# Two-layer block of attention, Fourier mixing and bidirectional mLSTM with modulated normalisation

A Trainium2 kernel in raw Bass, and a series of changes to it. Each change is traced through the code, then its result is given.

The kernel normalises and modulates 128-row tiles of the input, projects them, runs attention and a Fourier mix in the first layer and a bidirectional mLSTM scan in the second, and closes each layer with a gated output projection. In the projections, matmul operands are split into a high part and a low part, and `split_mm` adds three products in PSUM. A phase is built from blocks with one instruction stream per engine; most streams loop with `Fori` over pairs of tiles, and `p` picks one of two buffer slots. Within a phase, semaphores carry the order between engines: a producer raises one when it completes, and a consumer waits for a count computed from the tile number. `m.end()` frees a phase's buffers and clears its semaphores between all-engine barriers.

## The inputs

The reference program's inputs, by name, type and shape:

~~~text
x: float32 [1, 2048, 1024]
c: float32 [1, 1024]
ctx: float32 [1, 256, 1024]
c_ctx: float32 [1024]
ada_w: float32 [2, 1024, 3072]
ada_b: float32 [2, 3072]
post_ln_gain: float32 [2, 1024]
post_ln_bias: float32 [2, 1024]
even_w_in: float32 [1, 1024, 2560]
even_q_gain: float32 [1, 64]
even_k_gain: float32 [1, 64]
even_f_gain: float32 [1, 4, 64]
even_w_fmix: float32 [1, 4, 64, 64]
even_w_out: float32 [1, 1024, 1024]
odd_w_in: float32 [1, 1024, 5136]
odd_gate_bias: float32 [1, 16]
odd_w_out: float32 [1, 1024, 1024]
~~~

## The kernel

This version passes the check below. Parts that the changes do not touch are left out, as marked.

~~~python
from contextlib import ExitStack
import numpy as np
import concourse.bass as bass
from concourse import mybir
F32 = mybir.dt.float32
F32R = mybir.dt.float32r
ALU = mybir.AluOpType
ACT = mybir.ActivationFunctionType
AX = mybir.AxisListType
P = 128
D = 1024
KD = D // P
SEQ, CTX = 2048, 256
T = SEQ + CTX
NT = T // P
CT = CTX // P
LT = SEQ // P
GRID_W = 64
HD = 64
NQ, NKV = 12, 4
QPK = NQ // NKV
QW, KVW, FW = NQ * HD, NKV * HD, 256
MH, MD = 4, 256
W0_COLS = 2560
W1_COLS = 5 * D
CH = 512
EPS = 1e-6
ALPHA = 4.0 ** 0.25
MASKED = 1e30
C_QK, C_V, C_U, C_GATE = 0, QW + KVW, QW + 2 * KVW, QW + 2 * KVW + FW
C1_K, C1_V, C1_Q, C1_O, C1_Z = (i * D for i in range(5))
NR = 36
DIR_ROW = (0, 32)
PARTS = ((0, 10), (10, 8))
class Memory:
    def __init__(self, nc):
        self.nc, self.stack, self.all, self.sems = nc, ExitStack(), ExitStack(), []
    def sb(self, name, shape, dt=F32):
        return self.stack.enter_context(self.nc.sbuf_tensor(name, shape, dt))
    def ps(self, name, shape=(P, 512)):
        return self.stack.enter_context(self.nc.psum_tensor(name, list(shape), F32))
    def sem(self, name, count=None):
        new = [self.nc.alloc_semaphore(name if count is None else f"{name}{i}") for i in range(count or 1)]
        self.sems += new
        return new[0] if count is None else new
# ... lines 46 to 48 left out
    def end(self):
        self.stack.close()
        self.stack = ExitStack()
        if self.sems:
            self.nc.all_engine_barrier()
            self.nc.clear_and_free_semaphores(self.sems)
            self.nc.all_engine_barrier()
            self.sems = []
# ... lines 57 to 59 left out
    def did(self, ins):
        ins.then_inc(self.sem, 1)
        self.n += 1
    def wait(self):
        self.eng.wait_ge(self.sem, self.base + self.n)
def modulation(nc, m, a, s, keep):
# ... lines 66 to 81 left out
    NCH = 6
# ... lines 83 to 91 left out
    PER_LAYER = 6
    with nc.Block() as block:
        @block.sync
        def _(sp):
            sp.dma_start(ct[:], a["c_cols"]).then_inc(small, 16)
            sp.dma_start(bcol[:], a["ada_b_cols"]).then_inc(small, 16)
            for l in range(2):
                sp.dma_start(brow[:, l, :], a["ada_b"][l:l + 1, 2 * D:3 * D].broadcast_to([P, D])).then_inc(small, 16)
            for n in range(2 * NCH):
                l, c = n // NCH, n % NCH
                if n >= 2:
                    sp.wait_ge(*used[n - 2])
                sp.dma_start(wbuf[:, n % 2], a["ada_w"][l, :, c * CH:(c + 1) * CH].rearrange("(k p) n -> p k n", p=P)).then_inc(w_ld[n % 2], 16)
        @block.scalar
        def _(act):
            act.wait_ge(small, 64)
            nc.scalar.activation(sil[:], ct[:], ACT.Silu).then_inc(silu_done, 1)
            for n, (l, src, h) in enumerate(rows):
                act.wait_ge(row_done, n + 1)
                act.dma_start(s["gates"][l * 2 + src, :, h * CH:(h + 1) * CH], gate[:, n, :]).then_inc(st, 16)
            act.wait_ge(st, 16 * len(rows))
        @block.vector
        def _(dve):
# ... lines 115 to 118 left out
            for l in range(2):
# ... lines 120 to 125 left out
                for which in range(2):
                    v = cols[:, l, 8 * which:8 * which + 8, :]
                    nc.vector.tensor_copy(keep["mod"][:, l, which, CT:NT, :], v[:, :, 0].unsqueeze(1).broadcast_to([P, LT, KD])).then_inc(col_done, 1)
                    nc.vector.tensor_copy(keep["mod"][:, l, which, 0:CT, :], v[:, :, 1].unsqueeze(1).broadcast_to([P, CT, KD])).then_inc(col_done, 1)
                for h in range(2):
                    for src in range(2 - l):
                        dve.wait_ge(row_mm, nr + 1)
                        nc.vector.tensor_tensor(gate[:, nr, :], prow[nr % 2][:], brow[:, l, h * CH:(h + 1) * CH], ALU.add).then_inc(row_done, 1)
                        nr += 1
        @block.tensor
# ... lines 136 to 159 left out
def normalised(nc, m, layer, x_src, mod, h_hi, h_lo, first, count, ident):
    tag = f"ln{layer}{first}_"
    x = m.sb(tag + "x", [P, 2, D])
    xn = m.sb(tag + "xn", [P, 2, D])
    hf = m.sb(tag + "h", [P, 2, KD, P])
    stats = m.sb(tag + "stats", [P, 2, 2, 6])
    mv = m.sb(tag + "mv", [P, 2, 2])
    rstd = m.sb(tag + "rstd", [P, 2, 1])
    mcol = m.sb(tag + "mcol", [P, 2, 2, KD])
    half, eps = m.sb(tag + "half", [P, 1]), m.sb(tag + "eps", [P, 1])
    tp = [m.ps(tag + f"tp{i}", (P, 2, 512)) for i in range(2)]
    x_ld, x_used = m.sem(tag + "x_ld", 2), m.sem(tag + "x_used", 2)
    chain, var_done, rstd_done = m.sem(tag + "chain"), m.sem(tag + "var"), m.sem(tag + "rstd_done")
    tr_done, hf_done = m.sem(tag + "tr", 2), m.sem(tag + "hf", 2)
    hi_done, lo_done, ready = m.sem(tag + "hi", 2), m.sem(tag + "lo", 2), m.sem(tag + "ready")
    K = 3 + KD - 1
    with nc.Block() as block:
        @block.sync
        def _(sp):
            with sp.Fori(0, count // 2) as v:
                for p in range(2):
                    sp.wait_ge(x_used[p], v)
                    sp.dma_start(x[:, p, :], x_src[bass.ds((2 * v + p + first) * P, P), :]).then_inc(x_ld[p], 16)
        @block.vector
        def _(dve):
            with dve.Fori(0, count // 2) as v:
                for p in range(2):
                    base = (2 * v + p) * K
                    c = Steps(dve, chain, base)
                    dve.wait_ge(x_ld[p], 16 * v + 16)
                    for h in range(2):
                        c.did(nc.vector.bn_stats(stats[:, p, h, :], x[:, p, h * 512:(h + 1) * 512]))
                    c.wait()
                    c.did(nc.vector.tensor_copy(mcol[:, p], mod[:, layer, :, 2 * v + p + first, :]))
                    nc.vector.bn_aggr(mv[:, p, :], stats[:, p].rearrange("p a b -> p (a b)")).then_inc(var_done, 1)
                    dve.wait_ge(rstd_done, 2 * v + p + 1)
                    dve.wait_ge(tr_done[p], v)
                    nc.vector.tensor_scalar(xn[:, p, :], x[:, p, :], mv[:, p, 0:1], rstd[:, p, :], ALU.subtract, ALU.mult).then_inc(x_used[p], 1)
                    c.wait()
                    dve.wait_ge(tr_done[p], v + 1)
                    dve.wait_ge(lo_done[p], v)
                    for k in range(KD):
                        ins = nc.vector.tensor_scalar(hf[:, p, k, :], tp[p][:, k // 4, (k % 4) * P:(k % 4 + 1) * P],
                                                      mcol[:, p, 1, k:k + 1], mcol[:, p, 0, k:k + 1], ALU.mult, ALU.add)
                        if k < KD - 1:
                            c.did(ins)
                        else:
                            ins.then_inc(hf_done[p], 1)
                    assert c.n == K, c.n
        @block.gpsimd
        def _(pool):
            nc.gpsimd.memset(half[:], -0.5).then_inc(ready, 1)
            nc.gpsimd.memset(eps[:], EPS).then_inc(ready, 1)
            pool.wait_ge(ready, 2)
            with pool.Fori(0, count // 2) as v:
                for p in range(2):
                    n = 2 * v + p
                    pool.wait_ge(var_done, n + 1)
                    nc.gpsimd.tensor_tensor(rstd[:, p, :], mv[:, p, 1:2], eps[:], ALU.add).then_inc(ready, 1)
                    pool.wait_ge(ready, n + 3)
                    nc.gpsimd.tensor_tensor(rstd[:, p, :], rstd[:, p, :], half[:], ALU.pow).then_inc(rstd_done, 1)
                    pool.wait_ge(hi_done[p], v + 1)
                    nc.gpsimd.tensor_tensor(h_lo[:, :, n, :], hf[:, p], h_hi[:, :, n, :].bitcast(F32), ALU.subtract).then_inc(lo_done[p], 1)
        @block.scalar
        def _(act):
            with act.Fori(0, count // 2) as v:
                for p in range(2):
                    act.wait_ge(hf_done[p], v + 1)
                    nc.scalar.activation(h_hi[:, :, 2 * v + p, :], hf[:, p], ACT.Copy).then_inc(hi_done[p], 1)
        @block.tensor
        def _(pe):
            with pe.Fori(0, count // 2) as v:
                for p in range(2):
                    pe.wait_ge(x_used[p], v + 1)
                    pe.wait_ge(hf_done[p], v)
                    for k in range(KD):
                        tr = nc.tensor.transpose(tp[p][:, k // 4, (k % 4) * P:(k % 4 + 1) * P], xn[:, p, k * P:(k + 1) * P], ident[:])
                    tr.then_inc(tr_done[p], 1)
def split_mm(nc, out, s_hi, s_lo, m_hi, m_lo, start, stop):
    nc.tensor.matmul(out, s_hi, m_hi, start=start, stop=False)
    nc.tensor.matmul(out, s_hi, m_lo, start=False, stop=False)
    return nc.tensor.matmul(out, s_lo, m_hi, start=False, stop=stop)
def projected(nc, m, tag, w_src, out, h_hi, h_lo, wbuf, chunks, first, tiles, gates=None):
    wst, whi, wlo = wbuf
    nt = len(tiles)
    NS = nt // 2
# ... lines 246 to 251 left out
    if gates is not None:
# ... lines 253 to 255 left out
        spans = [(t0, min(4, nt - t0)) for t0 in range(0, nt, 4)]
    def over_chunks(eng, body):
        with eng.Fori(0, nch // 2) as v:
            for p in range(2):
# ... lines 260 to 262 left out
    with nc.Block() as block:
        @block.sync
        def _(sp):
            def store(c, v, p):
                for j in range(nt):
                    q = j % NS
                    sp.wait_ge(out_done[q], 2 * c + j // NS + 1)
                    sp.dma_start(out[(first + tiles[j]) * P:(first + tiles[j] + 1) * P, bass.ds((c + c0) * CH, CH)], stage[:, q, :]).then_inc(stored[q], 16)
            over_chunks(sp, store)
            for q in range(NS):
                sp.wait_ge(stored[q], 16 * 2 * nch)
        @block.scalar
        def _(act):
            if gates is not None:
                act.dma_start(wg[:], wg_src).then_inc(g_ld, 16)
                act.dma_start(gbias[:], gbias_src).then_inc(g_ld, 16)
            def load(c, v, p):
                act.wait_ge(lo_done, c)
                act.dma_start(wst[:], w_src[:, bass.ds((c + c0) * CH, CH)].rearrange("(k p) n -> p k n", p=P)).then_inc(w_ld, 16)
                act.wait_ge(w_ld, 16 * c + 16)
                act.wait_ge(used[p], v)
                nc.scalar.activation(whi[:, p], wst[:], ACT.Copy).then_inc(hi_done, 1)
            over_chunks(act, load)
        @block.gpsimd
        def _(pool):
            def split(c, v, p):
                pool.wait_ge(w_ld, 16 * c + 16)
                pool.wait_ge(hi_done, c + 1)
                nc.gpsimd.tensor_tensor(wlo[:, p], wst[:], whi[:, p].bitcast(F32), ALU.subtract).then_inc(lo_done, 1)
            over_chunks(pool, split)
# ... lines 293 to 333 left out
def projections(nc, m, a, s, keep, layer, graw):
    ncols = (W0_COLS, W1_COLS)[layer]
    x_src, w_src, out = ((a["x"], a["w0"], s["proj0"]), (s["x1"], a["w1"], s["proj1"]))[layer]
    for part, (first, count) in enumerate(PARTS):
# ... lines 338 to 359 left out
        m.end()
def wait(eng, sem, base, n):
    if not (isinstance(n, int) and n <= 0):
        eng.wait_ge(sem, base + n)
def heads(nc, m, a, s, keep, kres, vres):
    NHD = NQ + NKV
    raw = m.sb("hd_raw", [P, 2, C_GATE])
    rope = m.sb("hd_rope", [P, 2, 2, 32])
    sq = m.sb("hd_sq", [P, C_GATE])
    ss = m.sb("hd_ss", [P, C_GATE // HD])
    rs = m.sb("hd_rs", [P, C_GATE // HD])
    nrm = m.sb("hd_nrm", [P, NHD, HD])
    un = m.sb("hd_un", [P, 2, FW])
    gq = m.sb("hd_gq", [P, D])
    gf = m.sb("hd_gf", [P, FW])
    half, eps = m.sb("hd_half", [P, C_GATE // HD]), m.sb("hd_eps", [P, C_GATE // HD])
    prod = m.sb("hd_prod", [P, 4, NHD, 32])
    rot = m.sb("hd_rot", [P, 2, NHD, HD])
    parts = m.sb("hd_parts", [P, NQ + 2 * NKV, P], F32R)
    qt = m.sb("hd_qt", [P, 2, NQ, P], F32R)
    NGR = (NQ + 2 * NKV) // 4
    tp = [m.ps(f"hd_tp{i}") for i in range(NGR)]
    const, ld = m.sem("hd_const"), m.sem("hd_ld", 2)
    raw_used = m.sem("hd_raw_used", 2)
    sq_done, ss_done, rs_done, ready = m.sem("hd_sq_done"), m.sem("hd_ss_done"), m.sem("hd_rs_done"), m.sem("hd_ready")
# ... lines 385 to 389 left out
    with nc.Block() as block:
        @block.sync
        def _(sp):
            sp.dma_start(gq[:], a["qk_gain"].broadcast_to([P, D])).then_inc(const, 16)
            sp.dma_start(gf[:], a["f_gain"].broadcast_to([P, FW])).then_inc(const, 16)
            with sp.Fori(0, NT // 2) as v:
                for p in range(2):
                    t = 2 * v + p
                    sp.wait_ge(raw_used[p], v)
                    sp.dma_start(raw[:, p, :], s["proj0"][bass.ds(t * P, P), 0:C_GATE]).then_inc(ld[p], 16)
                    sp.dma_start(rope[:, p], a["rope"][bass.ds(t * P, P)]).then_inc(ld[p], 16)
        @block.scalar
        def _(act):
            with act.Fori(0, NT // 2) as v:
                for p in range(2):
# ... lines 405 to 408 left out
                    for g in range(NGR):
                        act.wait_ge(tr_done[g], n)
                    nc.scalar.activation(vres[:, n, :, 0:HD], raw[:, p, C_V:C_U].rearrange("p (h d) -> p h d", d=HD), ACT.Copy).then_inc(hi_done, 1)
                    act.wait_ge(rot_done, n + 1)
                    nc.scalar.activation(parts[:, 0:NHD, 0:HD], rot[:, p], ACT.Copy).then_inc(hi_done, 1)
                    nc.scalar.activation(parts[:, NQ:NHD, HD:P], rot[:, p, NQ:NHD, :], ACT.Copy).then_inc(hi_done, 1)
                    for g in (0, 2, 4):
                        act.wait_ge(tr_done[g], n + 1)
                        if g == 0:
                            act.wait_ge(stored[p], 16 * v)
# ... lines 419 to 423 left out
                    act.dma_start(s["q"][:, n].rearrange("h p n -> p h n"), qt[:, p].bitcast(F32)).then_inc(stored[p], 16)
                    act.wait_ge(un_done, n + 1)
                    act.dma_start(s["un"][bass.ds(n * P, P), :], un[:, p, :]).then_inc(un_stored[p], 16)
            for p in range(2):
                act.wait_ge(stored[p], 16 * (NT // 2))
                act.wait_ge(un_stored[p], 16 * (NT // 2))
        @block.gpsimd
        def _(pool):
            nc.gpsimd.memset(half[:], -0.5).then_inc(ready, 1)
            nc.gpsimd.memset(eps[:], HD * EPS).then_inc(ready, 1)
            pool.wait_ge(ready, 2)
            with pool.Fori(0, NT // 2) as v:
                for p in range(2):
                    n = 2 * v + p
                    pool.wait_ge(ss_done, n + 1)
                    nc.gpsimd.tensor_tensor(rs[:], ss[:], eps[:], ALU.add).then_inc(ready, 1)
                    pool.wait_ge(ready, n + 3)
                    nc.gpsimd.tensor_tensor(rs[:], rs[:], half[:], ALU.pow).then_inc(rs_done, 1)
                    pool.wait_ge(nrm_done, n + 1)
                    pool.wait_ge(rot_done, n)
                    for i in range(2):
                        nc.gpsimd.tensor_tensor(prod[:, 2 + i], nrm[:, :, 32:64], rope[:, p, 1 - i, :].unsqueeze(1).broadcast_to([P, NHD, 32]), ALU.mult).then_inc(prod_done, 1)
        @block.vector
        def _(dve):
            dve.wait_ge(const, 32)
            nc.vector.tensor_scalar(gq[:], gq[:], float(HD) ** 0.5, None, ALU.mult).then_inc(const, 1)
            nc.vector.tensor_scalar(gf[:], gf[:], float(HD) ** 0.5, None, ALU.mult).then_inc(const, 1)
            dve.wait_ge(const, 34)
            with dve.Fori(0, NT // 2) as v:
                for p in range(2):
                    n = 2 * v + p
                    K = 5
                    c = Steps(dve, chain, n * K)
                    dve.wait_ge(sq_done, n + 1)
                    nc.vector.tensor_reduce(ss[:], sq[:].rearrange("p (h d) -> p h d", d=HD), AX.X, ALU.add).then_inc(ss_done, 1)
                    dve.wait_ge(rs_done, n + 1)
                    dve.wait_ge(prod_done, 2 * n)
                    c.did(nc.vector.tensor_tensor(nrm[:], raw[:, p, 0:bq].rearrange("p (h d) -> p h d", d=HD), rs[:, 0:NHD].unsqueeze(2).broadcast_to([P, NHD, HD]), ALU.mult))
                    c.wait()
                    nc.vector.tensor_tensor(nrm[:], nrm[:], gq[:].rearrange("p (h d) -> p h d", d=HD), ALU.mult).then_inc(nrm_done, 1)
                    dve.wait_ge(un_stored[p], 16 * v)
                    c.did(nc.vector.tensor_tensor(un[:, p].rearrange("p (h d) -> p h d", d=HD), raw[:, p, C_U:C_GATE].rearrange("p (h d) -> p h d", d=HD),
                                                  rs[:, C_U // HD:].unsqueeze(2).broadcast_to([P, FW // HD, HD]), ALU.mult))
                    dve.wait_ge(nrm_done, n + 1)
                    for i in range(2):
                        c.did(nc.vector.tensor_tensor(prod[:, i], nrm[:, :, 0:32], rope[:, p, i, :].unsqueeze(1).broadcast_to([P, NHD, 32]), ALU.mult))
                    c.wait()
                    nc.vector.tensor_tensor(un[:, p], un[:, p], gf[:], ALU.mult).then_inc(un_done, 1)
                    dve.wait_ge(prod_done, 2 * n + 2)
                    c.did(nc.vector.tensor_tensor(rot[:, p, :, 0:32], prod[:, 0], prod[:, 2], ALU.subtract))
                    nc.vector.tensor_tensor(rot[:, p, :, 32:64], prod[:, 1], prod[:, 3], ALU.add).then_inc(rot_done, 1)
                    assert c.n == K
                    dve.wait_ge(hi_done, 3 * n + 1)
                    nc.vector.tensor_tensor(vres[:, n, :, HD:P], raw[:, p, C_V:C_U].rearrange("p (h d) -> p h d", d=HD), vres[:, n, :, 0:HD].bitcast(F32), ALU.subtract).then_inc(raw_used[p], 1)
                    dve.wait_ge(hi_done, 3 * n + 3)
                    dve.wait_ge(rot_done, n + 1)
                    nc.vector.tensor_tensor(parts[:, 0:NQ, HD:P], rot[:, p, 0:NQ, :], parts[:, 0:NQ, 0:HD].bitcast(F32), ALU.subtract).then_inc(lo_done, 1)
                    for i in range(2):
                        nc.vector.tensor_tensor(parts[:, NHD:, i * HD:(i + 1) * HD], rot[:, p, NQ:NHD, :], parts[:, NQ:NHD, 0:HD].bitcast(F32), ALU.subtract).then_inc(lo_done, 1)
                    for g in (1, 3):
                        dve.wait_ge(tr_done[g], n + 1)
                        src = tp[g][:].rearrange("p (h n) -> p h n", n=P)
                        dst = qt[:, p, 4 * g:4 * g + 4, :] if g < 3 else kres[:, 4 * (g - 3):4 * (g - 3) + 4, bass.ds(n * P, P)]
                        nc.vector.tensor_copy(dst, src).then_inc(tr_out[g], 1)
        @block.tensor
        def _(pe):
            with pe.Fori(0, NT // 2) as v:
                for p in range(2):
                    n = 2 * v + p
                    pe.wait_ge(lo_done, 3 * n + 3)
                    for g in range(NGR):
                        pe.wait_ge(tr_out[g], n)
                        for i in range(4):
                            tr = nc.tensor.transpose(tp[g][:, i * P:(i + 1) * P], parts[:, 4 * g + i, :].bitcast(F32), ident[:])
                        tr.then_inc(tr_done[g], 1)
def attention(nc, m, a, s, keep, kres, vres, tag, q0, nq, nk):
    groups = [(4 * b, min(4, nk - 4 * b)) for b in range((nk + 3) // 4)]
    G, M = len(groups), QPK * nq
    V = M // 2
# ... lines 503 to 526 left out
    OUT_AT, FOLD_AT, NORM_AT = min(2, G - 1), min(3, G - 1), G - 1
# ... lines 528 to 556 left out
            def body(g, i, p, v):
                if not (fixed(i) and i >= M - 2):
                    sp.wait_ge(s_done, (g * M + i + 1) * G)
                    load(g, i + 2, p)
                if p == 1 and not in_first(i):
                    for k in range(2):
                        store(g, i - 3 + k, k)
# ... lines 564 to 579 left out
            def body(g, i, p, v):
                act.wait_ge(bias_done, g * M + i + 1)
                for b, (t0, w) in enumerate(groups):
                    wait(act, t_done, (g * M + i - 2) * G, b + 1 if not in_first(i) else 0)
                    if b == 0 and not in_first(i):
                        act.wait_ge(r_done, 2 * (g * M + i - 1))
                    nc.scalar.activation(e[:, p, t0 * P:(t0 + w) * P], sc[b][:, 0:w * P], ACT.Exp, bias=nbias[:, p:p + 1], scale=scale,
                                         accum_out=esum[:, p, b:b + 1]).then_inc(e_done, 1)
                    if b:
                        hi(g, i, p, v, b - 1)
                    if p == 0 and b == OUT_AT and not in_first(i):
                        out(g, v - 1)
                hi(g, i, p, v, G - 1)
# ... lines 593 to 626 left out
            def body(g, i, p, v):
                for b in range(G):
                    if not is_last(i):
                        maximum(g, i + 1, b)
                        if b == G - 1:
                            bias(g, i + 1, 1 - p)
                    lo(g, i, p, b)
                    if p == 0 and b == NORM_AT and not in_first(i):
                        norm(g, v - 1)
                denominator(g, i, p)
# ... lines 637 to 673 left out
            def body(g, i, p, v):
                for b in range(G):
                    if not is_last(i):
                        scores(g, i + 1, 1 - p, v + p, b)
                    if p == 1 and b in own:
                        values(g, v, own[b])
                    if p == 0 and b in later and not in_first(i):
                        values(g, v - 1, later[b])
                    turned(g, i, p, b)
                    if p == 0 and b == FOLD_AT and not in_first(i):
                        folded(g, v - 1)
# ... lines 685 to 689 left out
def fourier(nc, m, a, s, keep):
    jobs = ((0, CT, "dft_ctx"), (CT, LT, "dft_lat"))
    H = LT // 2
# ... lines 693 to 707 left out
        def _(sp):
            sp.dma_start(head_tab[:], a["dft_head"].rearrange("c p n -> p c n")).then_inc(ld, 16)
            sp.dma_start(mix[:], a["fmix"].rearrange("c p n -> p c n")).then_inc(ld, 16)
            sp.dma_start(u[:], s["un"].rearrange("(t p) n -> p t n", p=P)).then_inc(ld, 16)
            for tab, (_, _, name) in zip(tabs, jobs):
                sp.dma_start(tab[:], a[name]).then_inc(ld, 16)
            for n, (j, R, r, _, _) in enumerate(outs):
                sp.wait_ge(o_out, n + 1)
                rows = s["four"][0:CTX] if j == 0 else s["four"][CTX:T]
                sp.dma_start(rows.rearrange("(m r) c -> r m c", r=R)[r], o[:, n % 2, :]).then_inc(stored[n % 2], 16)
            for i in range(2):
                sp.wait_ge(stored[i], 16 * (len(outs) // 2))
# ... lines 720 to 750 left out
        def _(act):
            act.wait_ge(g_mm, 1)
            nc.scalar.activation(g12[:], pg[:].rearrange("p (c h n) -> p c h n", c=2, h=2), ACT.Copy).then_inc(g_done, 1)
            for n in range(len(outs)):
                act.wait_ge(y_mm, n + 1)
                if n >= 2:
                    act.wait_ge(o_mm, n - 1)
                nc.scalar.activation(yt[:, n % 2], py[n % 2][:].rearrange("p (c n) -> p c n", c=4), ACT.Copy).then_inc(y_out, 1)
# ... lines 759 to 795 left out
def mixer_out(nc, m, a, s, keep, layer, out):
# ... lines 797 to 799 left out
    N = NT - t0
    w = a["w_out0"] if L0 else a["w_out1"]
    x_src = a["x"] if L0 else s["x1"]
    NIN = 2 if L0 else 4
# ... lines 804 to 832 left out
    with nc.Block() as block:
        @block.sync
        def _(sp):
# ... lines 836 to 839 left out
            def body(n, p, v):
                sp.wait_ge(y_done[p], v)
                rows = bass.ds((n + t0) * P, P)
                if L0:
                    sp.dma_start(ins[:, p, 0, 0:QW], s["attn"][rows, :]).then_inc(in_ld[p], 16)
                    sp.dma_start(ins[:, p, 0, QW:D], s["four"][rows, :]).then_inc(in_ld[p], 16)
                    sp.dma_start(ins[:, p, 1, :], s["proj0"][rows, C_GATE:W0_COLS]).then_inc(in_ld[p], 16)
                else:
                    for d in range(2):
                        sp.dma_start(ins[:, p, d, :], s["h"][d, bass.ds(n * P, P), :]).then_inc(in_ld[p], 16)
                    sp.dma_start(ins[:, p, 2:4, :], s["proj1"][rows, C1_O:W1_COLS].rearrange("p (i n) -> p i n", i=2)).then_inc(in_ld[p], 16)
                sp.wait_ge(x_used[p], v)
                sp.dma_start(x[:, p, :], x_src[rows, :]).then_inc(x_ld[p], 16)
                if first(n):
                    for h in range(2):
                        if h:
                            sp.wait_ge(w_lo, 1)
                        sp.dma_start(wst[:], w[:, h * CH:(h + 1) * CH].rearrange("(k p) n -> p k n", p=P)).then_inc(w_ld, 16)
            over_tiles(sp, body)
        @block.scalar
        def _(act):
            act.wait_ge(const, 16 * (4 if L0 else 3))
            fn = ACT.Silu if L0 else ACT.Sigmoid
            def body(n, p, v):
                act.wait_ge(in_ld[p], 48 * v + 48)
                if not first(n):
                    act.wait_ge(y_done[1 - p], v + p)
                nc.scalar.activation(sg[:], ins[:, p, NIN // 2:NIN, :], fn).then_inc(sg_done, 1)
                act.wait_ge(tr_done, n + 1)
                if not (isinstance(n, int) and n < 2):
                    act.wait_ge(mm_done, n - 1)
                nc.scalar.activation(y_hi[:, p], tp[p][:].rearrange("p a (k n) -> p (a k) n", n=P), ACT.Copy).then_inc(hi_done, 1)
            over_tiles(act, body)
        @block.gpsimd
        def _(pool):
            nc.gpsimd.memset(half[:], -0.5).then_inc(ready, 1)
            nc.gpsimd.memset(eps[:], EPS).then_inc(ready, 1)
            pool.wait_ge(ready, 2)
            pool.wait_ge(const, 16 * (4 if L0 else 3))
            def post(n, p, v):
                pool.wait_ge(var_done, n + 1)
                nc.gpsimd.tensor_tensor(rstd[:], mv[:, 1:2], eps[:], ALU.add).then_inc(ready, 1)
                pool.wait_ge(ready, n + 3)
                nc.gpsimd.tensor_tensor(rstd[:], rstd[:], half[:], ALU.pow).then_inc(rstd_done, 1)
                pool.wait_ge(nrm_done, n + 1)
                nc.gpsimd.tensor_tensor(fin[:, p, :], fin[:, p, :], beta[:], ALU.add).then_inc(fin_done, 1)
                pool.wait_ge(fin_done, n + 1)
                rows = out[bass.ds(n * P, P), :]
                pool.dma_start(rows, fin[:, p, :]).then_inc(stored[p], 16)
            def body(n, p, v):
                if not L0:
                    pool.wait_ge(sg_done, n + 1)
                    nc.gpsimd.tensor_tensor(ins[:, p, 3, :], ins[:, p, 3, :], sg[:, 1, :], ALU.mult).then_inc(zz, 1)
                if not first(n):
                    post(n - 1, 1 - p, v - 1 + p)
# ... lines 895 to 898 left out
        def _(dve):
            for h in range(2):
                dve.wait_ge(w_ld, 16 * (h + 1))
                nc.vector.tensor_copy(whi[:, :, h * CH:(h + 1) * CH], wst[:]).then_inc(w_hi, 1)
                dve.wait_ge(w_hi, h + 1)
                nc.vector.tensor_tensor(wlo[:, :, h * CH:(h + 1) * CH], wst[:], whi[:, :, h * CH:(h + 1) * CH].bitcast(F32), ALU.subtract).then_inc(w_lo, 1)
            dve.wait_ge(const, 16 * (4 if L0 else 3))
            K = 3
            def post(n, p, v):
                kind = (n * -1 + (NT + CT - 1)) // NT if L0 else 0
                c = Steps(dve, chain, n * K)
                dve.wait_ge(mm_done, n + 1)
                dve.wait_ge(nrm_done, n)
                nc.vector.tensor_tensor(r[:], acc[p][:].rearrange("p a n -> p (a n)"), gate[:, kind, :], ALU.mult).then_inc(acc_out, 1)
                dve.wait_ge(acc_out, n + 1)
                dve.wait_ge(x_ld[p], 16 * v + 16)
                nc.vector.scalar_tensor_tensor(r[:], x[:, p, :], ALPHA, r[:], ALU.mult, ALU.add).then_inc(x_used[p], 1)
                dve.wait_ge(x_used[p], v + 1)
                for h in range(2):
                    c.did(nc.vector.bn_stats(stats[:, h, :], r[:, h * 512:(h + 1) * 512]))
                c.wait()
                nc.vector.memset(held[:], 0.0)
                nc.vector.bn_aggr(mv[:], stats[:].rearrange("p a b -> p (a b)")).then_inc(var_done, 1)
                dve.wait_ge(rstd_done, n + 1)
                c.did(nc.vector.tensor_scalar(r[:], r[:], mv[:, 0:1], rstd[:], ALU.subtract, ALU.mult))
                c.wait()
                dve.wait_ge(stored[p], 16 * v)
                nc.vector.tensor_tensor(fin[:, p, :], r[:], gain[:], ALU.mult).then_inc(nrm_done, 1)
                assert c.n == K
            def body(n, p, v):
                dve.wait_ge(in_ld[p], 48 * v + 48)
                dve.wait_ge(sg_done, n + 1)
                if not (isinstance(n, int) and n < 2):
                    dve.wait_ge(tr_done, n - 1)
                if L0:
                    nc.vector.tensor_tensor(y[:, p, :], ins[:, p, 0, :], sg[:, 0, :], ALU.mult).then_inc(y_done[p], 1)
                else:
                    nc.vector.tensor_tensor(ins[:, p, 0, :], ins[:, p, 0, :], ins[:, p, 1, :], ALU.add).then_inc(h_sum, 1)
                    dve.wait_ge(h_sum, 2 * n + 1)
                    nc.vector.tensor_tensor(ins[:, p, 0, :], ins[:, p, 0, :], sg[:, 0, :], ALU.mult).then_inc(h_sum, 1)
                    dve.wait_ge(h_sum, 2 * n + 2)
                    dve.wait_ge(zz, n + 1)
                    nc.vector.tensor_tensor(y[:, p, :], ins[:, p, 0, :], ins[:, p, 3, :], ALU.mult).then_inc(y_done[p], 1)
                dve.wait_ge(hi_done, n + 1)
                nc.vector.tensor_tensor(y_lo[:, p], tp[p][:].rearrange("p a (k n) -> p (a k) n", n=P), y_hi[:, p].bitcast(F32), ALU.subtract).then_inc(lo_done, 1)
                if not first(n):
                    post(n - 1, 1 - p, v - 1 + p)
            over_tiles(dve, body, post)
        @block.tensor
        def _(pe):
            def products(n, p):
                if first(n):
                    pe.wait_ge(w_lo, 2)
                pe.wait_ge(lo_done, n + 1)
                if not (isinstance(n, int) and n < 2):
                    pe.wait_ge(acc_out, n - 1)
                for h in range(2):
                    for k in range(KD):
                        mm = split_mm(nc, acc[p][:, h, :], y_hi[:, p, k, :], y_lo[:, p, k, :], whi[:, k, h * CH:(h + 1) * CH], wlo[:, k, h * CH:(h + 1) * CH], k == 0, k == KD - 1)
                mm.then_inc(mm_done, 1)
            def body(n, p, v):
                pe.wait_ge(y_done[p], v + 1)
                if not (isinstance(n, int) and n < 2):
                    pe.wait_ge(lo_done, n - 1)
                for k in range(KD):
                    tr = nc.tensor.transpose(tp[p][:, k // 4, (k % 4) * P:(k % 4 + 1) * P], y[:, p, k * P:(k + 1) * P], keep["ident"][:])
                tr.then_inc(tr_done, 1)
                if not first(n):
                    products(n - 1, 1 - p)
            over_tiles(pe, body, lambda n, p, v: products(n, p))
    m.end()
def gate_rows(nc, m, a, keep, graw, mrow, cols, dec):
    R = NR
# ... lines 972 to 983 left out
    FW_, BW_ = slice(0, 32), slice(32, R)
# ... lines 985 to 987 left out
    with nc.Block() as block:
        @block.sync
        def _(sp):
            sp.dma_start(sel[:], a["sel"]).then_inc(ld, 16)
        @block.gpsimd
        def _(pool):
            for t in (arrs[0], arrs[1], mrow, decr):
                nc.gpsimd.memset(t[:], 0.0).then_inc(ready, 1)
        @block.scalar
        def _(act):
            nc.scalar.activation(tmp[:], graw[64:64 + R, :], ACT.Abs).then_inc(s_done, 1)
            act.wait_ge(s_done, 1)
            nc.scalar.activation(tmp[:], tmp[:], ACT.Exp, scale=-1.0).then_inc(s_done, 1)
            act.wait_ge(s_done, 2)
            nc.scalar.activation(tmp[:], tmp[:], ACT.Ln, bias=1.0).then_inc(s_done, 1)
            for n, (dst, sc) in enumerate(((arrs[0][64:64 + R, :], 1.0), (arrs[1][0:R, :], 1.0), (arrs[1][64:64 + R, :], -1.0), (decr[0:R, :], 1.0))):
                act.wait_ge(diff_done, n + 1)
                nc.scalar.activation(dst, dst, ACT.Exp, scale=sc).then_inc(s_done, 1)
        @block.vector
        def _(dve):
# ... lines 1008 to 1011 left out
            V = nc.vector
# ... lines 1013 to 1057 left out
        def _(pe):
            out_n = 0
            for n, (i, t0, w) in enumerate(blocks):
                if n == 0:
                    pe.wait_ge(scaled, 1)
                if i == 1 and t0 == 0:
                    pe.wait_ge(s_done, 6)
                if n >= 2:
                    pe.wait_ge(tr_out, sum(b[2] for b in blocks[:n - 1]))
                for t in range(w):
                    tr = nc.tensor.transpose(tp[n % 2][:, t * P:(t + 1) * P], arrs[i][:, (t0 + t) * P:(t0 + t + 1) * P], keep["ident"][:])
                tr.then_inc(tr_done, 1)
            pe.wait_ge(s_done, 7)
            pe.wait_ge(ld, 16)
            for r in range(2 * MH):
                mm = nc.tensor.matmul(pd[:, r * NT:(r + 1) * NT], sel[:, r, :], decr[:], start=True, stop=True)
            mm.then_inc(d_mm, 1)
def mlstm(nc, m, a, s, keep, mrow, cols, dec):
    VC = MD + 2
# ... lines 1077 to 1092 left out
    const, ready = m.sem("ml_const"), m.sem("ml_ready")
    ld = [[m.sem(f"ml_ld{d}{p}") for p in range(2)] for d in range(2)]
    col_done, tr_done, tr_out, sc_mm, mx_mm = (m.sem("ml_" + x) for x in ("col", "tr", "tr_out", "sc", "mx"))
    dw_done, sw_done, in_mm, st_mm, up_mm, vw_done = (m.sem("ml_" + x) for x in ("dw", "sw", "in", "st", "up", "vw"))
    inter_done, total_done, den_done, h_done, up_half, up_done = (m.sem("ml_" + x) for x in ("inter", "total", "den", "h", "up_half", "up_done"))
    stored = [[m.sem(f"ml_stored{d}{p}") for p in range(2)] for d in range(2)]
    U = [(p, d, hh) for p in range(2) for d in range(2) for hh in range(MH)]
    NU = len(U)
    TURNS = LT // 2
    chunk = lambda v, p, d: CT + 2 * v + p if d == 0 else v * -2 + (NT - 1 - p)
    ctx_chunk = lambda p, d: p if d == 0 else CT - 1 - p
    with nc.Block() as block:
        @block.sync
        def _(sp):
            sp.dma_start(sel[:], a["sel"]).then_inc(const, 16)
            sp.dma_start(mask[:], a["mask"].rearrange("d p n -> p d n")).then_inc(const, 16)
            sp.wait_ge(ready, 2)
            def load(d, p, c, with_q):
                rows = bass.ds(c * P, P)
                sp.dma_start(kb[:, d, p, :], s["proj1"][rows, C1_K:C1_K + D]).then_inc(ld[d][p], 16)
                sp.dma_start(vb[:, d, p, :, 0:MD], s["proj1"][rows, C1_V:C1_V + D].rearrange("p (h n) -> p h n", n=MD)).then_inc(ld[d][p], 16)
                if with_q:
                    sp.dma_start(qb[:, d, p, :], s["proj1"][rows, C1_Q:C1_Q + D]).then_inc(ld[d][p], 16)
            for p in range(2):
                for d in range(2):
                    load(d, p, ctx_chunk(p, d), False)
            with sp.Fori(0, TURNS) as v:
                for p in range(2):
                    for d in range(2):
                        sp.wait_ge(up_done, NU * v + p * 2 * MH + (d + 1) * MH)
                        load(d, p, chunk(v, p, d), True)
        @block.gpsimd
        def _(pool):
            nc.gpsimd.memset(vb[:, :, :, :, MD:MD + 1], 1.0).then_inc(ready, 1)
            nc.gpsimd.memset(vb[:, :, :, :, MD + 1:VC], 0.0).then_inc(ready, 1)
            def weighted(u, base, ldv, cv):
                p, d, hh = U[u]
                pool.wait_ge(ld[d][p], ldv)
                pool.wait_ge(col_done, cv + 2 * (p * 2 + d) + 2)
                wait(pool, up_mm, base, u - 1)
                nc.gpsimd.tensor_tensor(vw[:, u % 2, :], vb[:, d, p, hh, :], ccol[:, p, d, 0, 2 + d, hh:hh + 1].broadcast_to([P, VC]), ALU.mult).then_inc(vw_done, 1)
            def store(v, p, d):
                pool.wait_ge(h_done, NU * v + (p * 2 + d + 1) * MH)
                pool.dma_start(s["h"][d, bass.ds((chunk(v, p, d) - CT) * P, P), :], h[:, d, p, :]).then_inc(stored[d][p], 16)
            for u in range(NU):
                weighted(u, 0, 32, 0)
            with pool.Fori(0, TURNS) as v:
                pool.wait_ge(up_mm, NU * v + NU)
                for u in range(NU):
                    weighted(u, NU * v + NU, 48 * v + 80, 8 * v + 8)
# ... lines 1143 to 1149 left out
        def _(act):
            with act.Fori(0, TURNS) as v:
                b = NU * v
                def evacuate(u):
                    act.wait_ge(tr_done, b + u + 1)
                    act.wait_ge(st_mm, b + max(u - 1, 0))
                    nc.scalar.activation(qkt[:, u % 2], tp[u % 2][:].rearrange("p (k n) -> p k n", n=P), ACT.Copy).then_inc(tr_out, 1)
                def decays(u):
                    p, d, hh = U[u]
                    act.wait_ge(mx_mm, b + u + 1)
                    act.wait_ge(col_done, 8 * v + 8 + 2 * (p * 2 + d) + 2)
                    act.wait_ge(sw_done, b + max(u - 1, 0))
                    nc.scalar.activation(dw[:, u % 2, :], pmx[:, 0:P], ACT.Exp, bias=ccol[:, p, d, 0, d, hh:hh + 1], scale=-1.0).then_inc(dw_done, 1)
                def from_state(u):
                    p, d, hh = U[u]
                    act.wait_ge(st_mm, b + u + 1)
                    act.wait_ge(total_done, b + max(u - 1, 0))
                    nc.scalar.activation(inter[:, u % 2, :], pst[:, 0:VC], ACT.Copy, scale=ccol[:, p, d, 1, d, hh:hh + 1]).then_inc(inter_done, 1)
                evacuate(0)
                for u in range(NU):
# ... lines 1170 to 1176 left out
        def _(dve):
            V = nc.vector
# ... lines 1179 to 1311 left out
def tables():
# ... lines 1313 to 1322 left out
    for name, length in (("dft_lat", SEQ), ("dft_ctx", CTX)):
        R = length // P
# ... lines 1325 to 1338 left out
def program(nc, a, out):
    m = Memory(nc)
    dram = lambda name, shape: nc.dram_tensor(name, list(shape), F32, kind="Internal").ap()
# ... lines 1342 to 1353 left out
    for name, shape in (("mod", [P, 2, 2, NT, KD]), ("ident", [P, P])):
        keep[name] = m.all.enter_context(nc.sbuf_tensor("keep_" + name, shape, F32))
# ... lines 1356 to 1358 left out
        def _(sp):
            sp.dma_start(keep["ident"][:], a["ident"]).then_inc(setup, 16)
            sp.wait_ge(setup, 16)
# ... lines 1362 to 1366 left out
    m.end()
    attention(nc, m, a, s, keep, kres, vres, "ac_", 0, CT, CT)
    m.end()
    attention(nc, m, a, s, keep, kres, vres, "al_", CT, LT, NT)
    m.end()
    attention_stack.close()
    fourier(nc, m, a, s, keep)
    m.end()
    mixer_out(nc, m, a, s, keep, 0, s["x1"])
    graw = m.sb("graw", [P, T])
    gates_stack, m.stack = m.stack, ExitStack()
    projections(nc, m, a, s, keep, 1, graw)
    mrow, cols, dec = m.sb("mrow", [P, T]), m.sb("cols", [P, NT, 2, 4, MH]), m.sb("dec", [P, 2 * MH, NT])
    scan_stack, m.stack = m.stack, ExitStack()
    gate_rows(nc, m, a, keep, graw, mrow, cols, dec)
    m.end()
    mlstm(nc, m, a, s, keep, mrow, cols, dec)
    m.end()
    scan_stack.close()
    gates_stack.close()
    mixer_out(nc, m, a, s, keep, 1, out[0])
    m.all.close()
def kernel(**inputs):
    from concourse import bacc
    from concourse.bass_utils import run_bass_kernel_spmd
    arrays = {**laid_out(**inputs), **tables()}
    nc = bacc.Bacc("TRN2", target_bir_lowering=False, num_devices=1)
    feed = {f"in_{n}": v for n, v in arrays.items()}
    aps = {n: nc.dram_tensor(f"in_{n}", v.shape, mybir.dt.from_np(v.dtype), kind="ExternalInput").ap() for n, v in arrays.items()}
    out = nc.dram_tensor("out_0", (1, SEQ, D), F32, kind="ExternalOutput").ap()
# ... lines 1397 to 1400 left out
~~~

## The check

Each version is built for the chip and then run in the instruction-level simulator with its race detector on. The run must end, and the outputs must be finite and agree with the reference within bounds. A version can fail by a data race (a PSUM bank conflict among them), a semaphore race, a deadlock, NaN or inf, wrong values, a read of memory that it has not written, or a refusal by the build. The simulator fills memory that was never written with NaN and refuses most reads of bytes that still belong to an earlier tile.

## Change 1, to the kernel above

~~~diff
--- before.py
+++ after.py
@@ -430,14 +430,12 @@
         @block.gpsimd
         def _(pool):
             nc.gpsimd.memset(half[:], -0.5).then_inc(ready, 1)
-            nc.gpsimd.memset(eps[:], HD * EPS).then_inc(ready, 1)
-            pool.wait_ge(ready, 2)
             with pool.Fori(0, NT // 2) as v:
                 for p in range(2):
                     n = 2 * v + p
                     pool.wait_ge(ss_done, n + 1)
-                    nc.gpsimd.tensor_tensor(rs[:], ss[:], eps[:], ALU.add).then_inc(ready, 1)
-                    pool.wait_ge(ready, n + 3)
+                    nc.gpsimd.tensor_scalar(rs[:], ss[:], 1.0 / HD, EPS, ALU.mult, ALU.add).then_inc(ready, 1)
+                    pool.wait_ge(ready, n + 2)
                     nc.gpsimd.tensor_tensor(rs[:], rs[:], half[:], ALU.pow).then_inc(rs_done, 1)
                     pool.wait_ge(nrm_done, n + 1)
                     pool.wait_ge(rot_done, n)
@@ -446,9 +444,6 @@
         @block.vector
         def _(dve):
             dve.wait_ge(const, 32)
-            nc.vector.tensor_scalar(gq[:], gq[:], float(HD) ** 0.5, None, ALU.mult).then_inc(const, 1)
-            nc.vector.tensor_scalar(gf[:], gf[:], float(HD) ** 0.5, None, ALU.mult).then_inc(const, 1)
-            dve.wait_ge(const, 34)
             with dve.Fori(0, NT // 2) as v:
                 for p in range(2):
                     n = 2 * v + p
~~~

The change to `heads` computes `rs` on Pool with one `tensor_scalar` using `1.0 / HD` and `EPS`, and drops the `eps` memset and the scaling of `gq` and `gf`. Two things are to be checked: whether `rs` times the unscaled gains equals the original normalisation, and whether `ready` at `n + 2` implies that both the `half` memset and this tile's write of `rs` are complete.

In the kernel, `eps` held `HD * EPS` with `HD` = 64, so Pool formed `rs` = (`ss` + 64 · `EPS`)^-0.5, and Vector multiplied `gq` and `gf` by `float(HD) ** 0.5` = 8. The new `tensor_scalar` forms `ss` / 64 + `EPS` = (`ss` + 64 · `EPS`) / 64, and its power -0.5 is 8 · (`ss` + 64 · `EPS`)^-0.5. The factor 8 has moved from the gains into `rs`. The product of `rs[:, 0:NHD]` with `gq` in `nrm`, and that of `rs[:, C_U // HD:]` with `gf` in `un`, each carry it once. Vector still waits for 32 on `const`, the full count of the two gain loads.

`ready` gets 1 from `memset(half[:], -0.5)` and 1 from each tile's `tensor_scalar`. At `pool.wait_ge(ready, n + 2)` Pool has issued 1 + (n + 1) = n + 2 increments, so that value needs every one of them. The memset and this tile's write of `rs` are complete before the `ALU.pow` reads `half` and `rs`.

Verdict: it passes the check.

Result: the version passed the check.

## Change 2, to the kernel above

~~~diff
--- before.py
+++ after.py
@@ -189,13 +189,12 @@
                     dve.wait_ge(x_ld[p], 16 * v + 16)
                     for h in range(2):
                         c.did(nc.vector.bn_stats(stats[:, p, h, :], x[:, p, h * 512:(h + 1) * 512]))
+                    c.did(nc.vector.tensor_copy(mcol[:, p], mod[:, layer, :, 2 * v + p + first, :]))
                     c.wait()
-                    c.did(nc.vector.tensor_copy(mcol[:, p], mod[:, layer, :, 2 * v + p + first, :]))
                     nc.vector.bn_aggr(mv[:, p, :], stats[:, p].rearrange("p a b -> p (a b)")).then_inc(var_done, 1)
                     dve.wait_ge(rstd_done, 2 * v + p + 1)
                     dve.wait_ge(tr_done[p], v)
                     nc.vector.tensor_scalar(xn[:, p, :], x[:, p, :], mv[:, p, 0:1], rstd[:, p, :], ALU.subtract, ALU.mult).then_inc(x_used[p], 1)
-                    c.wait()
                     dve.wait_ge(tr_done[p], v + 1)
                     dve.wait_ge(lo_done[p], v)
                     for k in range(KD):
@@ -209,8 +208,7 @@
         @block.gpsimd
         def _(pool):
             nc.gpsimd.memset(half[:], -0.5).then_inc(ready, 1)
-            nc.gpsimd.memset(eps[:], EPS).then_inc(ready, 1)
-            pool.wait_ge(ready, 2)
+            pool.wait_ge(ready, 1)
             with pool.Fori(0, count // 2) as v:
                 for p in range(2):
                     n = 2 * v + p
~~~

The change to `normalised` moves the `mcol` copy ahead of the first `c.wait()`, drops the second, and removes the `eps` memset with its share of the initial `ready` wait. Two things are to be checked: whether the remaining `c.wait()` covers the `mcol` copy before `mcol` is read, and whether `eps` is written before Pool reads it and `ready` can reach `n + 3`.

`Steps` starts each tile at `(2 * v + p) * K`. Ahead of the remaining `c.wait()` stand two `bn_stats` and the `mcol` copy, each passed to `c.did`, so the wait is for base + 3, which is every `chain` increment issued so far. The copy is complete before `bn_aggr` and before the eight `tensor_scalar` instructions that read `mcol`. `c.n` still ends at 3 + 7 = 10 = `K`, so this place holds.

`eps` is still allocated, and Pool still reads it in `nc.gpsimd.tensor_tensor(rstd[:, p, :], mv[:, p, 1:2], eps[:], ALU.add)`. The deleted memset was its only writer in `normalised`. On the first tile Pool passes `pool.wait_ge(ready, 1)` and `var_done` at 1, and the add reads bytes that nothing has written.

A second fault lies behind it. `ready` gets 1 from `half` and n + 1 from the adds, n + 2 in all, while `pool.wait_ge(ready, n + 3)` asks for one more. That wait follows the add, so the unwritten read is met first.

Verdict: it reads memory that it has not written, or goes out of bounds.

Result: the version read memory that it had not written, or went out of bounds.

~~~text
RuntimeError: Attempt to read data for sbuf tensor ln00_eps (id: 26) accessed memory that's uninitialized
~~~

## Change 3, to the kernel above

~~~diff
--- before.py
+++ after.py
@@ -169,10 +169,9 @@
     half, eps = m.sb(tag + "half", [P, 1]), m.sb(tag + "eps", [P, 1])
     tp = [m.ps(tag + f"tp{i}", (P, 2, 512)) for i in range(2)]
     x_ld, x_used = m.sem(tag + "x_ld", 2), m.sem(tag + "x_used", 2)
-    chain, var_done, rstd_done = m.sem(tag + "chain"), m.sem(tag + "var"), m.sem(tag + "rstd_done")
+    stats_done, mcol_done, var_done, rstd_done = m.sem(tag + "stats"), m.sem(tag + "mcol"), m.sem(tag + "var"), m.sem(tag + "rstd_done")
     tr_done, hf_done = m.sem(tag + "tr", 2), m.sem(tag + "hf", 2)
     hi_done, lo_done, ready = m.sem(tag + "hi", 2), m.sem(tag + "lo", 2), m.sem(tag + "ready")
-    K = 3 + KD - 1
     with nc.Block() as block:
         @block.sync
         def _(sp):
@@ -182,30 +181,38 @@
                     sp.dma_start(x[:, p, :], x_src[bass.ds((2 * v + p + first) * P, P), :]).then_inc(x_ld[p], 16)
         @block.vector
         def _(dve):
-            with dve.Fori(0, count // 2) as v:
-                for p in range(2):
-                    base = (2 * v + p) * K
-                    c = Steps(dve, chain, base)
-                    dve.wait_ge(x_ld[p], 16 * v + 16)
-                    for h in range(2):
-                        c.did(nc.vector.bn_stats(stats[:, p, h, :], x[:, p, h * 512:(h + 1) * 512]))
-                    c.wait()
-                    c.did(nc.vector.tensor_copy(mcol[:, p], mod[:, layer, :, 2 * v + p + first, :]))
-                    nc.vector.bn_aggr(mv[:, p, :], stats[:, p].rearrange("p a b -> p (a b)")).then_inc(var_done, 1)
-                    dve.wait_ge(rstd_done, 2 * v + p + 1)
-                    dve.wait_ge(tr_done[p], v)
-                    nc.vector.tensor_scalar(xn[:, p, :], x[:, p, :], mv[:, p, 0:1], rstd[:, p, :], ALU.subtract, ALU.mult).then_inc(x_used[p], 1)
-                    c.wait()
-                    dve.wait_ge(tr_done[p], v + 1)
-                    dve.wait_ge(lo_done[p], v)
-                    for k in range(KD):
-                        ins = nc.vector.tensor_scalar(hf[:, p, k, :], tp[p][:, k // 4, (k % 4) * P:(k % 4 + 1) * P],
-                                                      mcol[:, p, 1, k:k + 1], mcol[:, p, 0, k:k + 1], ALU.mult, ALU.add)
-                        if k < KD - 1:
-                            c.did(ins)
-                        else:
-                            ins.then_inc(hf_done[p], 1)
-                    assert c.n == K, c.n
+            def statistics(n, p, v):
+                dve.wait_ge(x_ld[p], 16 * v + 16)
+                for h in range(2):
+                    nc.vector.bn_stats(stats[:, p, h, :], x[:, p, h * 512:(h + 1) * 512]).then_inc(stats_done, 1)
+                dve.wait_ge(stats_done, 2 * n + 2)
+                if not (isinstance(n, int) and n < 2):
+                    dve.wait_ge(hf_done[p], v)
+                nc.vector.tensor_copy(mcol[:, p], mod[:, layer, :, n + first, :]).then_inc(mcol_done, 1)
+                nc.vector.bn_aggr(mv[:, p, :], stats[:, p].rearrange("p a b -> p (a b)")).then_inc(var_done, 1)
+            def normalise(n, p, v):
+                dve.wait_ge(rstd_done, n + 1)
+                dve.wait_ge(tr_done[p], v)
+                nc.vector.tensor_scalar(xn[:, p, :], x[:, p, :], mv[:, p, 0:1], rstd[:, p, :], ALU.subtract, ALU.mult).then_inc(x_used[p], 1)
+            def modulate(n, p, v):
+                dve.wait_ge(mcol_done, n + 1)
+                dve.wait_ge(tr_done[p], v + 1)
+                dve.wait_ge(lo_done[p], v)
+                for k in range(KD):
+                    ins = nc.vector.tensor_scalar(hf[:, p, k, :], tp[p][:, k // 4, (k % 4) * P:(k % 4 + 1) * P],
+                                                  mcol[:, p, 1, k:k + 1], mcol[:, p, 0, k:k + 1], ALU.mult, ALU.add)
+                ins.then_inc(hf_done[p], 1)
+            def body(n, p, v):
+                statistics(n + 1, 1 - p, v + p)
+                modulate(n, p, v)
+                normalise(n + 1, 1 - p, v + p)
+            statistics(0, 0, 0)
+            normalise(0, 0, 0)
+            with dve.Fori(0, count // 2 - 1) as v:
+                for p in range(2):
+                    body(2 * v + p, p, v)
+            body(count - 2, 0, count // 2 - 1)
+            modulate(count - 1, 1, count // 2 - 1)
         @block.gpsimd
         def _(pool):
             nc.gpsimd.memset(half[:], -0.5).then_inc(ready, 1)
~~~

The change splits the Vector work of `normalised` into `statistics`, `normalise` and `modulate`, runs the next tile's statistics before the current tile's modulation, and replaces `chain` with `stats_done` and `mcol_done`. Two things are to be checked: whether the new order leaves no circular wait with Pool through `rstd_done` and `lo_done`, and whether each `mcol` slot is rewritten only after its last read.

Pool raises `rstd_done` for a tile, then waits on `hi_done[p]` and writes `h_lo`. Its `rstd_done` for tile n + 1 therefore needs `hi_done` of tile n, which the Scalar engine raises after `hf_done`. Vector's `body` issues `statistics(n + 1)`, `modulate(n)`, `normalise(n + 1)`, so `hf_done` of tile n is raised before Vector waits on `rstd_done` at n + 2. `modulate(n)` waits on `lo_done[p]` at v, which is tile n - 2. Pool writes that low part before its `rstd_done` for tile n - 1, which `normalise(n - 1)` has already waited for. No wait points at later Vector work.

Before tile n, slot `mcol[:, p]` was last read by the eight `tensor_scalar` instructions of tile n - 2, the eighth of which raises `hf_done[p]` to v. `statistics` waits for that count before its copy. The PSUM page of the Trainium skill states that VectorE's queue is strict FIFO, so the eighth stands for the other seven reads. Tile 0 skips the wait and tile 1 waits for 0, each on a slot not yet used.

Verdict: it passes the check.

Result: the version passed the check.

## Change 4, on top of change 3

~~~diff
--- before.py
+++ after.py
@@ -166,7 +166,8 @@
     mv = m.sb(tag + "mv", [P, 2, 2])
     rstd = m.sb(tag + "rstd", [P, 2, 1])
     mcol = m.sb(tag + "mcol", [P, 2, 2, KD])
-    half, eps = m.sb(tag + "half", [P, 1]), m.sb(tag + "eps", [P, 1])
+    half, eps, warm = m.sb(tag + "half", [P, 1]), m.sb(tag + "eps", [P, 1]), m.sb(tag + "warm", [P, 1])
+    hf2_done, warm_done = m.sem(tag + "hf2", 2), m.sem(tag + "warm_done")
     tp = [m.ps(tag + f"tp{i}", (P, 2, 512)) for i in range(2)]
     x_ld, x_used = m.sem(tag + "x_ld", 2), m.sem(tag + "x_used", 2)
     stats_done, mcol_done, var_done, rstd_done = m.sem(tag + "stats"), m.sem(tag + "mcol"), m.sem(tag + "var"), m.sem(tag + "rstd_done")
@@ -187,7 +188,7 @@
                     nc.vector.bn_stats(stats[:, p, h, :], x[:, p, h * 512:(h + 1) * 512]).then_inc(stats_done, 1)
                 dve.wait_ge(stats_done, 2 * n + 2)
                 if not (isinstance(n, int) and n < 2):
-                    dve.wait_ge(hf_done[p], v)
+                    dve.wait_ge(hf2_done[p], v)
                 nc.vector.tensor_copy(mcol[:, p], mod[:, layer, :, n + first, :]).then_inc(mcol_done, 1)
                 nc.vector.bn_aggr(mv[:, p, :], stats[:, p].rearrange("p a b -> p (a b)")).then_inc(var_done, 1)
             def normalise(n, p, v):
@@ -198,7 +199,7 @@
                 dve.wait_ge(mcol_done, n + 1)
                 dve.wait_ge(tr_done[p], v + 1)
                 dve.wait_ge(lo_done[p], v)
-                for k in range(KD):
+                for k in range(KD // 2):
                     ins = nc.vector.tensor_scalar(hf[:, p, k, :], tp[p][:, k // 4, (k % 4) * P:(k % 4 + 1) * P],
                                                   mcol[:, p, 1, k:k + 1], mcol[:, p, 0, k:k + 1], ALU.mult, ALU.add)
                 ins.then_inc(hf_done[p], 1)
@@ -218,20 +219,37 @@
             nc.gpsimd.memset(half[:], -0.5).then_inc(ready, 1)
             nc.gpsimd.memset(eps[:], EPS).then_inc(ready, 1)
             pool.wait_ge(ready, 2)
-            with pool.Fori(0, count // 2) as v:
-                for p in range(2):
-                    n = 2 * v + p
-                    pool.wait_ge(var_done, n + 1)
-                    nc.gpsimd.tensor_tensor(rstd[:, p, :], mv[:, p, 1:2], eps[:], ALU.add).then_inc(ready, 1)
-                    pool.wait_ge(ready, n + 3)
-                    nc.gpsimd.tensor_tensor(rstd[:, p, :], rstd[:, p, :], half[:], ALU.pow).then_inc(rstd_done, 1)
-                    pool.wait_ge(hi_done[p], v + 1)
-                    nc.gpsimd.tensor_tensor(h_lo[:, :, n, :], hf[:, p], h_hi[:, :, n, :].bitcast(F32), ALU.subtract).then_inc(lo_done[p], 1)
+            def inverse_deviation(n, p):
+                pool.wait_ge(var_done, n + 1)
+                nc.gpsimd.tensor_tensor(rstd[:, p, :], mv[:, p, 1:2], eps[:], ALU.add).then_inc(ready, 1)
+                pool.wait_ge(ready, n + 3)
+                nc.gpsimd.tensor_tensor(rstd[:, p, :], rstd[:, p, :], half[:], ALU.pow).then_inc(rstd_done, 1)
+            def low_part(n, p, v):
+                pool.wait_ge(hi_done[p], v + 1)
+                nc.gpsimd.tensor_tensor(h_lo[:, :, n, :], hf[:, p], h_hi[:, :, n, :].bitcast(F32), ALU.subtract).then_inc(lo_done[p], 1)
+            inverse_deviation(0, 0)
+            inverse_deviation(1, 1)
+            with pool.Fori(0, count // 2 - 1) as v:
+                for p in range(2):
+                    inverse_deviation(2 * v + p + 2, p)
+                    low_part(2 * v + p, p, v)
+            for p in range(2):
+                low_part(count - 2 + p, p, count // 2 - 1)
         @block.scalar
         def _(act):
+            act.wait_ge(ready, 1)
+            nc.scalar.activation(warm[:], half[:], ACT.Identity).then_inc(warm_done, 1)
             with act.Fori(0, count // 2) as v:
                 for p in range(2):
+                    act.wait_ge(mcol_done, 2 * v + p + 1)
+                    act.wait_ge(tr_done[p], v + 1)
+                    act.wait_ge(lo_done[p], v)
+                    for k in range(KD // 2, KD):
+                        ins = nc.scalar.activation(hf[:, p, k, :], tp[p][:, k // 4, (k % 4) * P:(k % 4 + 1) * P],
+                                                   ACT.Identity, bias=mcol[:, p, 0, k:k + 1], scale=mcol[:, p, 1, k:k + 1])
+                    ins.then_inc(hf2_done[p], 1)
                     act.wait_ge(hf_done[p], v + 1)
+                    act.wait_ge(hf2_done[p], v + 1)
                     nc.scalar.activation(h_hi[:, :, 2 * v + p, :], hf[:, p], ACT.Copy).then_inc(hi_done[p], 1)
         @block.tensor
         def _(pe):
~~~

The change gives half of each tile's modulation to the Scalar engine, signalled by `hf2_done`, and has Pool compute `rstd` two tiles ahead of `low_part`. Two things are to be checked: whether the Tensor engine's waits order its writes to `tp[p]` after the Scalar engine's reads, and whether the new Pool order leaves every wait on `var_done`, `hi_done` and `lo_done` satisfiable.

Before tile n's transposes the Tensor engine waits for `x_used[p]` at v + 1 and `hf_done[p]` at v. The Scalar engine read k = 4 to 7 of `tp[p]` for tile n - 2, and the last of its four activations raised `hf2_done[p]` to v; its queue is strict FIFO by the Trainium skill's PSUM page. `x_used[p]` reaches v + 1 only from `normalise(n)`, which Vector issues after `statistics(n)`, and that waits for `hf2_done[p]` at v. The Scalar reads thus precede the transposes by way of Vector, and `hf_done[p]` covers Vector's own four.

When Pool waits in `inverse_deviation(n + 2)`, it has issued the low parts through tile n - 1 and `inverse_deviation` through n + 1. `var_done` at n + 3 comes from `statistics(n + 2)`, behind `modulate(n)`, `normalise(n + 1)` and `hf2_done` of tile n. These need `lo_done` of tile n - 2 and `rstd_done` at n + 2, both already supplied. `low_part(n)` needs `hi_done` of tile n, whose two halves need no more of Pool than that `lo_done` and `rstd_done` at n + 1. No wait depends on a later Pool step.

Verdict: it passes the check.

Result: the version passed the check.

## Change 5, on top of change 4

~~~diff
--- before.py
+++ after.py
@@ -188,7 +188,7 @@
                     nc.vector.bn_stats(stats[:, p, h, :], x[:, p, h * 512:(h + 1) * 512]).then_inc(stats_done, 1)
                 dve.wait_ge(stats_done, 2 * n + 2)
                 if not (isinstance(n, int) and n < 2):
-                    dve.wait_ge(hf2_done[p], v)
+                    dve.wait_ge(hf_done[p], v)
                 nc.vector.tensor_copy(mcol[:, p], mod[:, layer, :, n + first, :]).then_inc(mcol_done, 1)
                 nc.vector.bn_aggr(mv[:, p, :], stats[:, p].rearrange("p a b -> p (a b)")).then_inc(var_done, 1)
             def normalise(n, p, v):
@@ -257,6 +257,7 @@
                 for p in range(2):
                     pe.wait_ge(x_used[p], v + 1)
                     pe.wait_ge(hf_done[p], v)
+                    pe.wait_ge(hf2_done[p], v)
                     for k in range(KD):
                         tr = nc.tensor.transpose(tp[p][:, k // 4, (k % 4) * P:(k % 4 + 1) * P], xn[:, p, k * P:(k + 1) * P], ident[:])
                     tr.then_inc(tr_done[p], 1)
~~~

The change makes `statistics` wait on `hf_done` instead of `hf2_done` and adds a wait on `hf2_done` before the Tensor engine's transposes. Two things are to be checked: whether the Scalar engine's reads of a `mcol` slot are ordered before the copy that rewrites it, and whether both engines' reads of `tp[p]` finish before the next transposes into it.

Slot `mcol[:, p]` has two readers in each tile. Vector's four `tensor_scalar` instructions (k = 0 to 3) end in `hf_done[p]`; the Scalar engine's four activations (k = 4 to 7), with `bias=mcol[:, p, 0, k:k + 1]`, end in `hf2_done[p]`. The copy for tile n now follows `dve.wait_ge(hf_done[p], v)`, which counts only Vector's reads of tile n - 2.

Vector's earlier waits reach the Scalar engine no further. `lo_done[p]` in `modulate(n - 2)` stands for tile n - 4, and `rstd_done` at n in `normalise(n - 1)` comes from a Pool step behind `low_part(n - 4)`. Of the Scalar engine's signals, the transposes awaited for tile n - 2 had themselves waited for no more than `hf2_done` of tile n - 4. So Vector can finish its four for tile n - 2 and overwrite the slot while the Scalar engine is still reading its bias and scale there.

For `tp[p]`, the Tensor engine waits for both `hf_done[p]` and `hf2_done[p]` at v, so both readers of tile n - 2 precede its writes. That place holds; the rewrite of `mcol` is a race.

Verdict: it fails with a data race.

Result: the version failed with a data race.

~~~text
RaceCondition: Single-core race (core 0)
WRITE(ln00_mcol) without proper synchronization with prior op READ(ln00_mcol) which is Activation instruction #9, but this WRITE is only synchronized with Activation instructions through #7.
Prior Instruction I-738 : ACT Activation wait:S[ln00_lo0]>=R[Activation_Activation___fori_724_i_snap_727] out=[dt.float32@ln00_h_set+512:[[2048, 128], [1, 128]]] in=[dt.float32@ln00_tp0_set+512:[[1024, 128], [1, 128]], dt.float32@ln00_mcol_set+4:[[32, 128], [1, 1]], dt.float32@ln00_mcol_set+12:[[32, 128], [1, 1]], 0] func=ActivationFunctionType.Identity 
Current Instruction I-608 : DVE TensorCopy out=[dt.float32@ln00_mcol_set:[[32, 128], [1, 16]]] in=[dt.float32@keep_mod_set:R[DVE_tmp_613][[576, 128], [144, 2], [1, 8]]]  update:S[ln00_mcol]++1
~~~

## Change 6, on top of change 4

~~~diff
--- before.py
+++ after.py
@@ -237,8 +237,8 @@
                 low_part(count - 2 + p, p, count // 2 - 1)
         @block.scalar
         def _(act):
-            act.wait_ge(ready, 1)
-            nc.scalar.activation(warm[:], half[:], ACT.Identity).then_inc(warm_done, 1)
+            act.wait_ge(x_ld[0], 16)
+            nc.scalar.activation(warm[:], x[:, 0, 0:1], ACT.Identity).then_inc(warm_done, 1)
             with act.Fori(0, count // 2) as v:
                 for p in range(2):
                     act.wait_ge(mcol_done, 2 * v + p + 1)
@@ -257,6 +257,7 @@
                 for p in range(2):
                     pe.wait_ge(x_used[p], v + 1)
                     pe.wait_ge(hf_done[p], v)
+                    pe.wait_ge(hf2_done[p], v)
                     for k in range(KD):
                         tr = nc.tensor.transpose(tp[p][:, k // 4, (k % 4) * P:(k % 4 + 1) * P], xn[:, p, k * P:(k + 1) * P], ident[:])
                     tr.then_inc(tr_done[p], 1)
~~~

The change makes the Scalar engine's warm-up activation read `x` after `x_ld[0]` instead of `half` after `ready`, and adds a wait on `hf2_done` before the transposes. Two things are to be checked: whether the added wait can always be met, and whether the warm-up read of `x[:, 0, 0:1]` is ordered before the load that next overwrites that slot.

The added wait asks for `hf2_done[p]` at v before tile n's transposes, which is the Scalar engine's half of tile n - 2. That half waits for `mcol_done` at n - 1, `tr_done[p]` at v, raised by the transposes of tile n - 2, and `lo_done[p]` at v - 1. None of these needs tile n's transposes, so the wait can be met.

Slot 0 of `x` is next written by the load at v = 1, behind `sp.wait_ge(x_used[0], v)`. The first increment of `x_used[0]` comes from `normalise(0, 0, 0)`. Vector reaches it through `x_ld[0]`, `stats_done` and `rstd_done`, and Pool supplies the last after waits on `var_done` and its own `ready`. No Scalar instruction is in that chain, and `warm_done`, raised by the warm-up, is waited on by no engine in `normalised`. Once `x_ld[0]` is 16, the Scalar engine may still hold the warm-up while Vector consumes the slot and the load overwrites `x[:, 0, 0:1]`.

`warm` has no reader here, so on a chip either value would leave the output unchanged. The read and the write are nonetheless unordered, which is a data race.

Verdict: it fails with a data race.

Result: the version failed with a data race.

~~~text
RaceCondition: Single-core race (core 0)
WRITE(ln00_x) without proper synchronization with prior op READ(ln00_x) which is Activation instruction #8, but this WRITE is only synchronized with Activation instructions through #7. The current op is SDMA packets on HWDGE queue of SP (qSPDynamicHW) engines 0,1,2,3,4,5,6,7,8,9,10,11,12,13,14,15 (#19 on engine 0).
Prior Instruction I-723 : ACT Activation wait:S[ln00_x_ld0]>=16 out=[dt.float32@ln00_warm_set:[[1, 128], [1, 1]]] in=[dt.float32@ln00_x_set:[[2048, 128], [1, 1]], 0, 1, 0] func=ActivationFunctionType.Identity  update:S[ln00_warm_done]++1
[cut]
~~~

## Change 7, on top of change 1

~~~diff
--- before.py
+++ after.py
@@ -372,7 +372,7 @@
     un = m.sb("hd_un", [P, 2, FW])
     gq = m.sb("hd_gq", [P, D])
     gf = m.sb("hd_gf", [P, FW])
-    half, eps = m.sb("hd_half", [P, C_GATE // HD]), m.sb("hd_eps", [P, C_GATE // HD])
+    half = m.sb("hd_half", [P, C_GATE // HD])
     prod = m.sb("hd_prod", [P, 4, NHD, 32])
     rot = m.sb("hd_rot", [P, 2, NHD, HD])
     parts = m.sb("hd_parts", [P, NQ + 2 * NKV, P], F32R)
@@ -444,6 +444,9 @@
         @block.vector
         def _(dve):
             dve.wait_ge(const, 32)
+            nc.vector.tensor_scalar(gq[:], gq[:], float(HD) ** 0.5, None, ALU.mult).then_inc(const, 1)
+            nc.vector.tensor_scalar(gf[:], gf[:], float(HD) ** 0.5, None, ALU.mult).then_inc(const, 1)
+            dve.wait_ge(const, 34)
             with dve.Fori(0, NT // 2) as v:
                 for p in range(2):
                     n = 2 * v + p
~~~

The change removes the `hd_eps` buffer from `heads` and multiplies `gq` and `gf` by `float(HD) ** 0.5` before the loop. Two things are to be checked: whether no remaining instruction in `heads` refers to `eps`, and whether the scale carried by `rs` and the scale carried by `gq` and `gf` together give the intended normalisation.

In the version it starts from, Pool's normalisation reads `ss`, the immediates `1.0 / HD` and `EPS`, and `half`. The small constant comes from `EPS` itself, so the `tensor_scalar` and the `ALU.pow` after it have no use for the `hd_eps` buffer, and removing it does not alter `rs`.

That `tensor_scalar` gives `ss` / 64 + `EPS`, so `rs` = (`ss` / 64 + `EPS`)^-0.5 = 8 · (`ss` + 64 · `EPS`)^-0.5. This is the full reciprocal root of the mean over `HD` = 64, with the factor 8 inside. The change also multiplies `gq` and `gf` by `float(HD) ** 0.5` = 8, and `dve.wait_ge(const, 34)` makes both products complete before the loop, since 32 + 2 = 34.

`nrm` is multiplied by `rs[:, 0:NHD]` and then by `gq`, so queries and keys carry 8 twice and come out 8 times too large. Their dot products grow by 64 before the `ACT.Exp` of attention. `un` takes `rs[:, C_U // HD:]` and `gf` and is also 8 times too large. Every wait is met, but the values are wrong.

Verdict: it gives wrong values.

Result: the version gave wrong values.

~~~text
output 0 (1, 2048, 1024): relative error 8.589e-01 (under 2e-2 is asked for); farthest at (0, 823, 34): -0.4196031093597412 for 7.570435047149658
~~~
